# A change to a kernel

A Trainium2 kernel in Tile. Each change is traced through the code before it is run; then its result is given, and at the end why.

## The inputs

From the reference program:

~~~python
D_MODEL = 1024
BATCH = 1
SEQ = 512
DEPTH = 1
CHUNK = 64
HG_HEADS = 8
HG_DK = 64
HG_DV = 64
HG_WIDTH = HG_HEADS * HG_DK
CONV_WIDTH = 512
CONV_K = 3
N_BRANCH = 2
PEER_HEADS = 8
PEER_NKEYS = 128
PEER_N = PEER_NKEYS * PEER_NKEYS
PEER_QDIM = 256
PEER_HALF = PEER_QDIM // 2
PEER_TOPK = 16
PEER_BLOCK = 128
EPS = 1e-6
IN_SPLITS = [HG_WIDTH] * 4 + [CONV_WIDTH] * 3 + [N_BRANCH * D_MODEL]
IN_COLS = sum(IN_SPLITS)
GRID_W = 64
CTX_LEN = 256
N_MIXERS = 2
N_A_LAYERS = (DEPTH + N_MIXERS - 1) // N_MIXERS
N_B_LAYERS = DEPTH // N_MIXERS
POOL_WINDOWS = (2, 4, 8, 16)
POOL_GROUPS = 4
POOL_GROUP_DIM = D_MODEL // POOL_GROUPS
NA_HEADS = 16
NA_HEAD_DIM = D_MODEL // NA_HEADS
WIN_H = 8
WIN_W = 16
COL_BAND = 2 * WIN_W
D_FF = 2816
CONV_W = 3
ADA_CHUNKS = 6
NEG_INF = -1e30
_drawn_inputs = setup_inputs
def setup_inputs(seed=0):
    out = dict(first_inputs(seed))
    for name, value in second_inputs(seed + 1).items():
        if name != "x":
            out[name + "_2"] = value
    return out
def setup_inputs(seed=0):
    import zlib
    import numpy as np
    out = dict(_drawn_inputs(seed))
    spreads = {}
    factors = {'hg_lb_logits': 4.496,
     'hg_out_norm_g': 10.971,
     'norm_final_g': 2.747,
     'mix_pre_g_2': 10.828,
     'mix_post_g_2': 11.461,
     'ffn_pre_g_2': 2.702,
     'ffn_post_g_2': 11.958,
     'ffn_conv_b_2': 7.491,
     'norm_ffn_g': 3.525}
    for name, (base, spread) in spreads.items():
        noise = np.random.default_rng([zlib.crc32(name.encode()), seed]).standard_normal(out[name].shape)
        drawn = base * np.exp(spread * noise) if base else spread * noise
        out[name] = __import__('jax').numpy.asarray(drawn.astype(out[name].dtype))
    for name, factor in factors.items():
        out[name] = (out[name] * factor).astype(out[name].dtype)
    return out
~~~

## The kernel

This version passes the check below. Parts that the changes do not touch are left out, as marked.

~~~python
from contextlib import ExitStack
import concourse.bass as bass
import concourse.tile as tile
from concourse import mybir
from concourse._compat import with_exitstack
F32 = mybir.dt.float32
F32R = mybir.dt.float32r
F16 = mybir.dt.float16
U8 = mybir.dt.uint8
I32 = mybir.dt.int32
U32 = mybir.dt.uint32
AF = mybir.ActivationFunctionType
OP = mybir.AluOpType
AX = mybir.AxisListType
PSUM = bass.MemoryType.PSUM
DRAM = bass.MemoryType.DRAM
P = 128
T = 512
D = 1024
KC = D // P
NT = T // P
EPS = 1e-6
NEG = -3.0e38
NH = 8
TOPK = 16
NFF = 22
NCAND = 112
GRP = 4
WB = 8
SB = 32
TG = 96
ND = T - TG
NEARLY = 64
LAG = 4
RATE_ROUTE = 2
RATE = (0.7, 2.6)
VEC = {}
# ... lines 38 to 46 left out
NVEC = _n
class Weights:
    def __init__(self, nc, pool, sources):
        self.nc, self.pool, self.src = nc, pool, sources
        self.raw, self.parts, self.used = [], [], 0
    def load(self, n):
        while len(self.raw) < min(n, len(self.src)):
            src, k = self.src[len(self.raw)]
            raw = self.pool.tile([P, k, P], F32, name="wraw", tag="wraw", bufs=3)
            self.nc.sync.dma_start(raw, src)
            self.raw.append(raw)
    def split(self, n):
        nc = self.nc
        while len(self.parts) < min(n, len(self.src)):
            i = len(self.parts)
            self.load(i + 1)
            raw, k = self.raw[i], self.src[i][1]
            hi = self.pool.tile([P, k, P], F32R, name="whi", tag="whi", bufs=2)
            nc.scalar.copy(hi, raw)
            lo = self.pool.tile([P, k, P], F32R, name="wlo", tag="wlo", bufs=2)
            nc.gpsimd.tensor_tensor(lo, raw, hi.bitcast(F32), OP.subtract)
            self.parts.append((hi, lo))
            self.raw[i] = None
            self.load(i + 3)
    def get(self):
        self.split(self.used + 1)
        w = self.parts[self.used]
        self.parts[self.used] = None
        self.used += 1
        self.split(self.used + 1)
        return w
@with_exitstack
def block_kernel(ctx, tc, I, out, dbg=None):
    nc = tc.nc
    dbg = dbg or {}
    def dump(name, t):
        if name in dbg:
            nc.sync.dma_start(dbg[name], t)
    cst = ctx.enter_context(tc.tile_pool(name="cst", bufs=1))
    wp = ctx.enter_context(tc.tile_pool(name="wp", bufs=2))
    ps = ctx.enter_context(tc.tile_pool(name="ps", bufs=4, space=PSUM))
    dram = ctx.enter_context(tc.tile_pool(name="dram", bufs=1, space=DRAM))
    ctx.enter_context(tc.manual_schedule())
    HF, HQ, HV, HGATE, CB, CC, CH, GA = 4, 0, 8, 12, 16, 20, 24, 28
    order = [("f", 0), ("q", 0), ("v", 0), ("f", 1), ("q", 1), ("v", 1)]
    order += [(k, c) for c in (0, 1) for k in ("cc", "ch", "cb")]
    order += [("g", 0), ("g", 1)]
    order += [(k, c) for c in (2, 3) for k in ("f", "q", "v")]
    order += [(k, c) for c in (2, 3) for k in ("cc", "ch", "cb")]
    order += [("g", 2), ("g", 3)]
    base = {"f": HF, "q": HQ, "v": HV, "g": HGATE, "cb": CB, "cc": CC, "ch": CH}
    seq = [(I["w_in"][base[k] + c], KC) for k, c in order]
    AHEAD = 3
    gates = [(m, b) for m in range(KC) for b in range(2)]
    seq += [(I["w_in"][GA + 8 * b + m], KC) for m, b in gates[:2 * AHEAD]]
    for m in range(KC):
        seq.append((I["w_br"][m], KC))
        seq += [(I["w_in"][GA + 8 * b + k], KC) for k, b in gates[2 * (m + AHEAD):2 * (m + AHEAD + 1)]]
    seq += [(I["w_out"][m], KC) for m in range(KC)]
    seq += [(I["w_q"][m], KC) for m in range(16)]
    seq += [(I["u"][j], KC) for j in range(P)]
    seq += [(I["w_up"][f + NFF * b], KC) for f in range(NFF) for b in range(2)]
    seq += [(I["w_down"][m][:, k:min(k + KC, NFF)], min(KC, NFF - k)) for m in range(KC)
            for k in range(0, NFF, KC)]
    W = Weights(nc, wp, seq)
    vec = cst.tile([P, NVEC], F32, name="vec")
    nc.sync.dma_start(vec, I["vecs"])
    xa = cst.tile([P, KC, T], F32, name="xa")
    for c in range(0, KC, 2):
        nc.sync.dma_start(xa[:, c:c + 2], I["xT"][:, c:c + 2])
    W.load(2)
    ident = cst.tile([P, P], F32, name="ident")
    nc.sync.dma_start(ident, I["ident"])
    iof = cst.tile([P, P], F32, name="iof")
    nc.sync.dma_start(iof, I["iota"])
    ones = cst.tile([P, P], F32, name="ones")
    nc.vector.memset(ones, 1.0)
    hones = cst.tile([P, P], F32, name="hones")
# ... lines 125 to 127 left out
    mods = cst.tile([P, 48], F32, name="mods")
    cs = cst.tile([P, 8], F32, name="cs")
    def V(name, i, n=1):
        o, w = VEC[name]
        return vec[:, o + i:o + i + n]
    def acc_tile(name="acc"):
        return ps.tile([P, T], F32, name=name, tag="acc", bufs=3)
    def aux_tile(name="aux", shape=None):
        return ps.tile(shape or [P, T], F32, name=name, tag="aux", bufs=5)
    def split(src, hi, lo, lo_engine=None):
        nc.scalar.copy(hi, src)
        (lo_engine or nc.vector).tensor_tensor(lo, src, hi.bitcast(F32), OP.subtract)
    def mm3(acc, w, wc, x, xc, n, first=True, last=True, t0=0):
        hi, lo = w
        xh, xl = x
        acc = acc[:, :T - t0]
        for k in range(n):
            nc.tensor.matmul(acc, hi[:, wc + k], xh[:, xc + k, t0:], start=first and k == 0, stop=False)
            nc.tensor.matmul(acc, hi[:, wc + k], xl[:, xc + k, t0:], start=False, stop=False)
            nc.tensor.matmul(acc, lo[:, wc + k], xh[:, xc + k, t0:], start=False,
                             stop=last and k == n - 1)
    def product(x, t0=0):
        w = W.get()
        acc = acc_tile()
        mm3(acc, w, 0, x, 0, KC, t0=t0)
        return acc
    def inv_rms(ss, pool, n, tag="nrm"):
        ms = pool.tile([P, T], F32, name="ms", tag=tag + "a", bufs=1)
        rc = pool.tile([P, T], F32, name="rc", tag=tag + "c", bufs=1)
        r = pool.tile([P, T], F32, name="r", tag=tag + "r", bufs=1)
# ... lines 158 to 167 left out
    def square(src, pool, scale=1.0):
        sq = pool.tile([P, T], F32, name="sq", tag="sq", bufs=3)
        nc.scalar.activation(sq, src, AF.Square, scale=scale)
        return sq
    def gather_sum(ss, c, sq):
        nc.tensor.matmul(ss, ones, sq, start=c == 0, stop=c == KC - 1)
    later = []
    def flush():
        todo = later[:]
        later.clear()
        for f in todo:
            f()
    with ExitStack() as st:
        pa = st.enter_context(tc.tile_pool(name="pa", bufs=1))
        hh = pa.tile([P, KC, T], F32R, name="hh")
        hl = pa.tile([P, KC, T], F32R, name="hl")
        yah = pa.tile([P, 4, T], F32R, name="yah")
        yal = pa.tile([P, 4, T], F32R, name="yal")
        ybh = pa.tile([P, 4, T], F32R, name="ybh")
        ybl = pa.tile([P, 4, T], F32R, name="ybl")
        h = (hh, hl)
        with tc.tile_pool(name="pn", bufs=1) as pn:
# ... lines 190 to 194 left out
            for c in range(KC):
                t = pn.tile([P, T], F32, name="h", tag="h", bufs=3)
# ... lines 197 to 200 left out
        def gate():
            m, b = gates.pop(0)
            acc = product(h)
            g = pa.tile([P, T], F32, name="gt", tag=f"gt{b}", bufs=AHEAD + 1)
            nc.scalar.activation(g, acc, AF.Sigmoid)
            gt[m, b] = g
        with tc.tile_pool(name="ph", bufs=1) as ph:
            masks = ph.tile([P, 8, P], U8, name="masks")
            mf = ph.tile([P, 8, P], F32, name="mf")
            nc.sync.dma_start(mf, I["masks"])
            nc.vector.tensor_copy(masks, mf)
            lb = ph.tile([P, 4], F32, name="lb")
            lbm = ph.tile([P, 4], F32, name="lbm")
            le = ph.tile([P, 2, 4], F32, name="le")
# ... lines 215 to 226 left out
            for i in range(2):
                kp = ph.tile([P, 2, T], F32, name=f"kp{i}")
                nc.gpsimd.memset(kp[64:, 0], 0.0)
                nc.gpsimd.memset(kp[:64, 1], 0.0)
                pr = ph.tile([P, 2, 10, P], F32, name=f"pr{i}")
# ... lines 232 to 235 left out
            def halves():
                return ((s, slice(64 * s, 64 * s + 64)) for s in range(2))
            def finish(kind, c, acc):
                if kind == "f":
                    sg = ph.tile([P, T], F32, name="sgf", tag="sg", bufs=2)
                    nc.scalar.activation(sg, acc, AF.Sigmoid)
                    f = ph.tile([P, T], F32, name="f", tag="f", bufs=2)
# ... lines 243 to 248 left out
                elif kind == "q":
                    sg = ph.tile([P, T], F32, name="sgq", tag="sg", bufs=2)
                    nc.scalar.activation(sg, acc, AF.Sigmoid)
                    qc = ph.tile([P, T], F32, name="qc", tag="qc", bufs=2)
                    nc.vector.scalar_tensor_tensor(qc, acc, 0.125, sg, op0=OP.mult, op1=OP.mult)
                    qs[c] = qc
                elif kind == "v":
                    vt = ph.tile([P, T], F32, name="vt", tag="vt", bufs=1)
                    nc.scalar.copy(vt, acc)
                    def turn():
                        pv = aux_tile("pv", [P, NT, P])
                        for t in range(NT):
                            nc.tensor.transpose(pv[:, t], vt[:, t * P:(t + 1) * P], ident)
                        v = ph.tile([P, NT, P], F32, name="v", tag="v", bufs=2)
                        nc.scalar.copy(v, pv)
                        vs[c] = v
                    later.append(turn)
                elif kind == "g":
                    sg = ph.tile([P, T], F32, name="sgg", tag="sgg", bufs=2)
# ... lines 268 to 270 left out
                elif kind == "cc":
                    cc = ph.tile([P, T], F32, name="cc", tag="cc", bufs=1)
                    nc.scalar.copy(cc, acc)
                    conv["cc"] = cc
                elif kind == "ch":
                    z = ph.tile([P, T + 2], F32, name="z", tag="z", bufs=1)
                    nc.gpsimd.memset(z[:, 0:2], 0.0)
                    nc.vector.tensor_tensor(z[:, 2:], acc, conv["cc"], OP.mult)
                    y = ph.tile([P, T], F32, name="y", tag="y", bufs=1)
# ... lines 280 to 291 left out
            def hgrn(c):
                qc, tot, kp, pr = qs[c], fs[c], kps[c % 2], prs[c % 2]
                def scores(mi):
                    for s in range(2):
                        sc = aux_tile("sc", [P, NT, P])
                        for t in range(NT):
                            b = slice(t * P, (t + 1) * P)
                            nc.tensor.matmul(sc[:, t], kp[:, s, b], qc[:, b], start=True, stop=True)
                        nc.vector.copy_predicated(
                            pr[:, s, 0:4], masks[:, mi:mi + 1].to_broadcast([P, NT, P]), sc)
                def blocks(pairs, o):
                    for s in range(2):
                        sc = aux_tile("sc", [P, NT, P])
                        for i, (tb, sb) in enumerate(pairs):
                            nc.tensor.matmul(sc[:, i], kp[:, s, sb * P:(sb + 1) * P],
                                             qc[:, tb * P:(tb + 1) * P], start=True, stop=True)
                        nc.scalar.copy(pr[:, s, o:o + len(pairs)], sc[:, :len(pairs)])
# ... lines 309 to 311 left out
                for li in range(9):
# ... lines 313 to 330 left out
                    tot = ph.tile([P, nb], F32, name="tot", tag=f"tot{li}", bufs=2)
                    nc.vector.tensor_tensor(tot, tv[:, :, 0], tv[:, :, 1], OP.mult)
                    yield
                po = aux_tile("po")
# ... lines 335 to 339 left out
                osq = ph.tile([P, T], F32, name="osq", tag="osq", bufs=1)
# ... lines 341 to 351 left out
            def advance():
                for g in gens[:]:
                    if next(g, "end") == "end":
                        gens.remove(g)
                if queue and queue[0] in ready and len(gens) < 2:
                    gens.append(hgrn(queue.pop(0)))
# ... lines 358 to 369 left out
        with tc.tile_pool(name="pm", bufs=1) as pm:
            mh = pm.tile([P, KC, T], F32R, name="mh")
            ml = pm.tile([P, KC, T], F32R, name="ml")
            def ada():
                for n in range(12):
                    a = pm.tile([P, T], F32, name="aacc", tag="aacc", bufs=2)
                    for half in range(2):
                        raw = pm.tile([P, 4, T], F32, name="araw", tag="araw", bufs=3)
# ... lines 378 to 386 left out
                    def columns(n=n, a=a):
                        pt = aux_tile("pt", [P, 4, P])
                        for k in range(4):
                            nc.tensor.transpose(pt[:, k], a[:, k * P:(k + 1) * P], ident)
                        nc.vector.tensor_reduce(mods[:, 4 * n:4 * n + 4], pt, AX.X, OP.add)
# ... lines 392 to 397 left out
            def merge(m, pa_, pb_):
                a, b = gt[m, 0], gt[m, 1]
                nc.vector.tensor_tensor(a, pa_, a, OP.mult)
                nc.vector.tensor_tensor(b, pb_, b, OP.mult)
                nc.gpsimd.tensor_tensor(a, a, b, OP.add)
                def halve():
                    split(a, mh[:, m], ml[:, m])
                later.append(halve)
# ... lines 406 to 437 left out
            r1 = cst.tile([P, T], F32, name="r1")
# ... lines 439 to 443 left out
    wdr = dram.tile([ND // SB, P, P, SB], F32, name="wdr")
    gdr = dram.tile([NEARLY, P, ND], F32, name="gdr")
    u_rows = I["un"]
    v_rows = I["v"].rearrange("j i c d -> (j i) (c d)")
    def top16(v, ix, s):
        nc.vector.max(v[:, 0:8], s)
        nc.vector.max_index(ix[:, 0:8], v[:, 0:8], s)
        nc.vector.match_replace(s, v[:, 0:8], s, NEG)
        nc.vector.max(v[:, 8:16], s)
        nc.vector.max_index(ix[:, 8:16], v[:, 8:16], s)
    with ExitStack() as st:
        pb = st.enter_context(tc.tile_pool(name="pb", bufs=1))
        h2h = pb.tile([P, KC, T], F32R, name="h2h")
        h2l = pb.tile([P, KC, T], F32R, name="h2l")
        ht = pb.tile([P, KC, P], F32, name="ht")
        h2 = (h2h, h2l)
        act = pb.tile([P, P], F32, name="act")
        gg = pb.tile([P, P], F32, name="gg")
        iu = pb.tile([P, P], I32, name="iu")
        iv = pb.tile([P, P], I32, name="iv")
        ot = pb.tile([P, D], F32, name="ot")
        nc.gpsimd.memset(ot, 0.0)
        pe = st.enter_context(tc.tile_pool(name="pe", bufs=1))
        st2 = ExitStack()
        pt_ = st2.enter_context(tc.tile_pool(name="pt", bufs=1))
        tops = [pt_.tile([P, 16, 16], F32, name=f"tv{t}") for t in range(NT)]
        topi = [pt_.tile([P, 16, 16], U32, name=f"ti{t}") for t in range(NT)]
        iot = pt_.tile([P, P, WB], F16, name="iot")
        iot16 = pt_.tile([P, TOPK, TOPK], F16, name="iot16")
        with tc.tile_pool(name="pq", bufs=1) as pq:
            keys = pq.tile([P, 16, P], F32, name="keys")
            nc.sync.dma_start(keys, I["keys"])
            hs = []
            for c in range(KC):
                t = pq.tile([P, T], F32, name=f"h{c}")
# ... lines 479 to 482 left out
            def rows_of_h():
                for b in range(2):
                    pht = aux_tile("pht", [P, 4, P])
                    for k in range(4):
                        nc.tensor.transpose(pht[:, k], hs[4 * b + k][:, :P], ident)
                    nc.scalar.copy(ht[:, 4 * b:4 * b + 4], pht)
                nc.vector.tensor_copy(iot, iof[:, :, None].to_broadcast([P, P, WB]))
                nc.vector.tensor_copy(iot16, iof[:, :TOPK, None].to_broadcast([P, TOPK, TOPK]))
            later.append(rows_of_h)
            for m in range(16):
                acc = product(h2)
                flush()
                q = pq.tile([P, T], F32, name="q", tag="q", bufs=2)
                nc.scalar.copy(q, acc)
                def score(m=m, q=q):
                    psc = aux_tile("psc", [P, NT, P])
                    for t in range(NT):
                        nc.tensor.matmul(psc[:, t], q[:, t * P:(t + 1) * P], keys[:, m],
                                         start=True, stop=True)
                    s = pq.tile([P, NT, P], F32, name="s", tag="s", bufs=3)
                    nc.scalar.copy(s, psc)
                    for t in range(NT):
                        top16(tops[t][:, m], topi[t][:, m], s[:, t])
                later.append(score)
            flush()
        rows, fetched = [], [0]
        def fetch():
            n = fetched[0]
            fetched[0] += 1
            if n >= LAG and n - LAG < 2 * P:
                b, k = divmod(n - LAG, P)
                x = rows[n - LAG]
                rows[n - LAG] = None
                if b == 0:
                    nc.vector.scalar_tensor_tensor(
                        x, x, 1.0, ht.rearrange("p c d -> p (c d)")[:TG],
                        op0=OP.mult, op1=OP.mult, accum_out=act[:TG, k:k + 1])
                    if k == P - 1:
                        nc.scalar.activation(act[:TG], act[:TG], AF.Gelu)
                        nc.vector.tensor_tensor(act[:TG], act[:TG], gg[:TG], OP.mult)
                else:
                    nc.vector.scalar_tensor_tensor(ot[:TG], x, act[:TG, k:k + 1], ot[:TG],
                                                   op0=OP.mult, op1=OP.add)
            if n < 2 * P:
                b, k = divmod(n, P)
                x = pe.tile([P, D], F32, name="rows", tag="rows", bufs=LAG)[:TG]
                nc.gpsimd.indirect_dma_start(
                    out=x, out_offset=None, in_=v_rows if b else u_rows,
                    in_offset=bass.IndirectOffsetOnAxis(ap=(iv if b else iu)[:TG, k:k + 1], axis=0))
                rows.append(x)
        credit = [0.0]
        def fetches(rate):
            credit[0] += rate
            while credit[0] >= 1 and fetched[0] < 2 * P + LAG:
                credit[0] -= 1
                fetch()
        def product1():
            acc = product(h2, TG)
            g = pe.tile([P, ND], F32, name="ga", tag="ga", bufs=3)
            nc.scalar.activation(g, acc[:, :ND], AF.Gelu)
            return g
        def route(pool):
            def sb(name, shape, dt=F32, bufs=1):
                return pool.tile(shape, dt, name=name, tag=name, bufs=bufs)
            for t in range(NT):
# ... lines 548 to 552 left out
                for o, a0, na, nb in ((0, 0, 4, 16), (64, 4, 12, 4)):
                    nc.vector.tensor_tensor(
                        cand[:, :, o:o + na * nb].rearrange("p h (a b) -> p h a b", b=nb),
                        vv[:, :, 0, a0:a0 + na, None].to_broadcast([P, NH, na, nb]),
                        vv[:, :, 1, None, :nb].to_broadcast([P, NH, na, nb]), OP.add)
                yield
                ts = sb("ts", [P, NH, 16])
                pos = sb("pos", [P, NH, 16], U32)
                for hd in range(NH):
                    top16(ts[:, hd], pos[:, hd], cand[:, hd])
                    if hd % 2:
                        yield
                g = sb("g", [P, NH, 16])
                nc.vector.tensor_tensor(g, ts, ts[:, :, 0:1].to_broadcast([P, NH, 16]), OP.subtract)
                nc.scalar.activation(g, g, AF.Exp)
                ab = sb("ab", [P, 2, NH, 16], U32)
# ... lines 569 to 575 left out
                nc.vector.tensor_scalar(ab2[:, 0], ab2[:, 0], 2, None, op0=OP.logical_shift_right)
                nc.vector.tensor_scalar(ab2[:, 0], ab2[:, 0], 12, None, op0=OP.subtract)
                for i in range(2):
                    nc.vector.copy_predicated(ab[:, i], big, ab2[:, i])
                abf = sb("abf", [P, 2, NH, 16], F16)
                nc.vector.tensor_copy(abf, ab)
                yield
                four = sb("four", [P, 4, P])
                ixv = ixf.rearrange("p (h two) k -> p h two k", two=2)
                for i in range(2):
                    eq = sb("eq", [P, NH, 16, 16], F16)
                    nc.vector.tensor_tensor(eq, iot16[:, None].to_broadcast([P, NH, 16, 16]),
                                            abf[:, i, :, None, :].to_broadcast([P, NH, 16, 16]),
                                            OP.is_equal)
                    nc.vector.tensor_tensor(
                        eq, eq, ixv[:, :, i, :, None].to_broadcast([P, NH, 16, 16]), OP.mult)
                    n = 16
                    while n > 2:
                        n //= 2
                        nc.vector.tensor_tensor(eq[:, :, :n], eq[:, :, :n], eq[:, :, n:2 * n], OP.add)
                    nc.vector.tensor_tensor(four[:, i].rearrange("p (h k) -> p h k", k=16),
                                            eq[:, :, 0], eq[:, :, 1], OP.add)
                    yield
                sm = sb("sm", [P, NH])
                nc.vector.tensor_reduce(sm, g, AX.X, OP.add)
                nc.vector.reciprocal(sm, sm)
                nc.vector.tensor_tensor(g, g, sm[:, :, None].to_broadcast([P, NH, 16]), OP.mult)
                gf = g.rearrange("p h k -> p (h k)")
                if t == 0:
                    nc.vector.tensor_copy(gg, gf)
                    nc.vector.scalar_tensor_tensor(iu, four[:, 0], float(P), four[:, 1],
                                                   op0=OP.mult, op1=OP.add)
                    nc.vector.scalar_tensor_tensor(iv, four[:, 1], float(P), four[:, 0],
                                                   op0=OP.mult, op1=OP.add)
                gh = sb("gh", [P, P], F16)
                nc.vector.tensor_scalar(gh, gf, 16384.0, None, op0=OP.mult)
                nc.vector.tensor_copy(four[:, 2], gh)
                nc.vector.scalar_tensor_tensor(four[:, 3], gf, 16384.0, four[:, 2],
                                               op0=OP.mult, op1=OP.subtract)
                yield
                pt = aux_tile("pt", [P, 4, P])
                for i in range(4):
                    nc.tensor.transpose(pt[:, i], four[:, i], ident)
                ft = sb("ft", [P, 4, P], F16, 2)
                nc.scalar.copy(ft, pt)
                yield
                def spread(u, L, R, Rl, stage):
                    for w in range(0, WB, 4):
                        pw = aux_tile("pw", [P, 4, P])
                        for k in range(4):
                            nc.tensor.matmul(pw[:, k], L[:, :, w + k], R[:, :, w + k],
                                             start=True, stop=False)
                            nc.tensor.matmul(pw[:, k], L[:, :, w + k], Rl[:, :, w + k],
                                             start=False, stop=True)
                        o = u % SB + w
                        nc.scalar.activation(stage[:, :, o:o + 4].rearrange("p j t -> p t j"),
                                             pw, AF.Copy, scale=1.0 / 16384.0)
                    if u % SB == SB - WB:
                        nc.scalar.dma_start(wdr[(t * P + u - TG) // SB], stage)
                prev = None
                for u in range(max(0, TG - t * P), P, WB):
                    if u % SB == 0:
                        stage = sb("stage", [P, P, SB], F32, 3)
                    def row(i):
                        return ft[:, i, None, u:u + WB].to_broadcast([P, P, WB])
                    L = sb("L", [P, P, WB], F16, 2)
                    R = sb("R", [P, P, WB], F16, 2)
                    Rl = sb("Rl", [P, P, WB], F16, 2)
                    nc.vector.tensor_tensor(R, iot, row(1), OP.is_equal)
                    (nc.gpsimd if u // WB % 2 else nc.vector).tensor_tensor(Rl, R, row(3), OP.mult)
                    nc.vector.tensor_tensor(L, iot, row(0), OP.is_equal)
                    nc.vector.tensor_tensor(R, R, row(2), OP.mult)
                    if prev:
                        spread(*prev)
                    prev = (u, L, R, Rl, stage)
                    yield
                spread(*prev)
        early = 0
        with tc.tile_pool(name="pr", bufs=1) as pr_:
            steps = route(pr_)
            live = True
            while live:
                if early < NEARLY:
                    g = product1()
                    nc.scalar.dma_start(gdr[early], g)
                    early += 1
                flush()
                for _ in range(RATE_ROUTE):
                    live = live and next(steps, "end") != "end"
        st2.close()
        pd = st.enter_context(tc.tile_pool(name="pd", bufs=1))
        NG = P // GRP
        wts, vraw, vsp, hid, loaded = {}, {}, {}, {}, {}
        def load_early(j):
            if j < early:
                loaded[j] = pe.tile([P, ND], F32, name="gr", tag="ga", bufs=3)
                nc.sync.dma_start(loaded[j], gdr[j])
        def load_gates(g):
            if g < NG:
                wts[g] = pd.tile([P, ND // SB, GRP, SB], F32, name="wt", tag="wt", bufs=2)
                nc.sync.dma_start(wts[g], wdr[:, :, GRP * g:GRP * g + GRP].rearrange("b i j t -> i b j t"))
        def load_v(j):
            g, i = divmod(j, GRP)
            if i == 0:
                vraw[g] = pd.tile([P, GRP, KC, P], F32, name="vraw", tag="vraw", bufs=2)
            nc.sync.dma_start(vraw[g][:, i], I["v"][j])
        def split_v(g, q):
            if 0 <= g < NG:
                src = vraw[g][:, :, 2 * q:2 * q + 2]
                vh = pd.tile([P, GRP, 2, P], F32R, name="vh", tag="vh", bufs=2)
                vl = pd.tile([P, GRP, 2, P], F32R, name="vl", tag="vl", bufs=2)
                split(src, vh, vl, nc.gpsimd)
                vsp[g, q] = vh, vl
        def hidden(j):
            g, i = divmod(j, GRP)
            a = loaded.pop(j) if j < early else product1()
            av = a.rearrange("p (b t) -> p b t", t=SB)
            nc.vector.tensor_tensor(av, av, wts[g][:, :, i], OP.mult)
            xh = pd.tile([P, ND], F32R, name="xh", tag="xh", bufs=2 * GRP)
            xl = pd.tile([P, ND], F32R, name="xl", tag="xl", bufs=2 * GRP)
            split(a, xh, xl)
            hid[j] = xh, xl
        def product2(g, q):
            vh, vl = vsp.pop((g, q))
            for m in (2 * q, 2 * q + 1):
                po = aux_tile("po2")[:, :ND]
                for i in range(GRP):
                    xh, xl = hid[GRP * g + i]
                    nc.tensor.matmul(po, vh[:, i, m % 2], xh, start=i == 0, stop=False)
                    nc.tensor.matmul(po, vh[:, i, m % 2], xl, start=False, stop=False)
                    nc.tensor.matmul(po, vl[:, i, m % 2], xh, start=False, stop=i == GRP - 1)
                nc.vector.tensor_tensor(xa[:, m, TG:], po, xa[:, m, TG:], OP.add)
                done(g, m)
        def done(g, m):
            if g < NG - 1:
                return
            sq, sq3 = square(xa[:, m], pd), square(xa[:, m], pd, V("norm_final_g", m))
            def add(m=m, sq=sq, sq3=sq3):
                gather_sum(ss, m, sq)
                gather_sum(ss3, m, sq3)
            flush()
            later.append(add)
        load_gates(0)
        load_early(0)
        load_early(1)
        for j in range(P + GRP):
            g, q = divmod(j, GRP)
            if j < P:
                load_v(j)
                load_early(j + 2)
                if q == 1:
                    load_gates(g + 1)
                hidden(j)
                fetches(RATE[j >= early])
            elif j == P:
                ss, ss3 = aux_tile("ss"), aux_tile("ss3")
            if g:
                product2(g - 1, q)
            g1, q1 = divmod(j + 1, GRP)
            split_v(g1 - 1, q1)
            if j == P - 1:
                while fetched[0] < 2 * P + LAG:
                    fetch()
                for b in range(2):
                    pot = aux_tile("pot", [P, 4, P])
                    for c in range(4):
                        nc.tensor.transpose(pot[:, c, :TG], ot[:TG, (4 * b + c) * P:(4 * b + c + 1) * P],
                                            ident[:TG, :TG])
                    nc.vector.tensor_tensor(xa[:, 4 * b:4 * b + 4, :TG], pot[:, :, :TG],
# ... lines 745 to 747 left out
    with ExitStack() as st:
        p2 = st.enter_context(tc.tile_pool(name="p2", bufs=1))
        rf = inv_rms(ss, p2, D, "nf")
        r3 = p2.tile([P, T], F32, name="r3")
# ... lines 752 to 755 left out
        def col(name):
            return p2.tile([P, KC], F32, name=name)
        def m_(i):
            return mods[:, 8 * i:8 * i + 8]
# ... lines 760 to 766 left out
        with tc.tile_pool(name="pp", bufs=1) as pp:
            edge = pp.tile([P, 4, 2, 8], F32, name="edge")
            nc.sync.dma_start(edge, I["edge"])
            pw = []
            for i in range(2):
                raw = pp.tile([P, KC, P], F32, name=f"pwr{i}")
                nc.sync.dma_start(raw, I["pool_w"][i])
                wh = pp.tile([P, KC, P], F32R, name=f"pwh{i}")
                wl = pp.tile([P, KC, P], F32R, name=f"pwl{i}")
                split(raw, wh, wl, nc.gpsimd)
                pw.append((wh, wl))
            yp = pp.tile([P, KC, T], F32, name="yp")
            W_ = T + 16
            ssy = aux_tile("ssy")
            us = []
            for i in range(4):
                u = pp.tile([P, W_], F32, name=f"u{i}")
# ... lines 784 to 787 left out
            def window(g):
# ... lines 789 to 796 left out
                for k in range(2):
                    c = 2 * g + k
                    s, n, h_ = us[c % 4], W_, 1
                    while h_ < w:
                        n -= h_
                        s2 = pp.tile([P, W_], F32, name="s2", tag=f"s{h_}{k}", bufs=2)
# ... lines 803 to 806 left out
            def mix(g):
                w = 2 << g
                dh = pp.tile([P, 2, T], F32R, name="dh", tag="dh", bufs=2)
                dl = pp.tile([P, 2, T], F32R, name="dl", tag="dl", bufs=2)
                for k in (1, 0):
# ... lines 812 to 817 left out
                    d = pp.tile([P, T], F32, name="d", tag="d", bufs=2)
# ... lines 819 to 849 left out
        pz = st.enter_context(tc.tile_pool(name="pz", bufs=1))
        ah = pz.tile([P, NFF, T], F32R, name="ah")
        al = pz.tile([P, NFF, T], F32R, name="al")
        with tc.tile_pool(name="pf", bufs=1) as pf:
            uh = pf.tile([P, KC, T], F32R, name="uh")
            ul = pf.tile([P, KC, T], F32R, name="ul")
            for c in range(KC):
                u = pf.tile([P, T], F32, name="u2", tag="u2", bufs=3)
# ... lines 858 to 863 left out
            for f in range(NFF):
                hv = []
                for b in range(2):
                    i = f + NFF * b
                    acc = product((uh, ul))
                    hb = pf.tile([P, T], F32, name="hf", tag=f"hf{b}", bufs=2)
# ... lines 870 to 881 left out
        with tc.tile_pool(name="pg", bufs=1) as pg:
            fo = pg.tile([P, KC, T], F32, name="fo")
# ... lines 884 to 900 left out
def _layout(x):
    import numpy as np
    f = lambda n: np.asarray(x[n])
    def cols(a):
        return a.reshape(-1, P).T
    def tiles(w):
        k, m = w.shape
        return w.reshape(k // P, P, m // P, P).transpose(2, 1, 0, 3)
# ... lines 909 to 917 left out
    a = {
# ... lines 919 to 926 left out
        "w_in": tiles(f("w_in")[0]),
        "w_br": np.concatenate([tiles(f("w_branch_hg")[0]), tiles(f("w_branch_conv")[0])], axis=2),
        "w_out": tiles(f("w_out")[0]),
        "w_q": tiles(f("peer_w_query")[0]),
        "keys": np.stack([f("peer_keys1")[0], f("peer_keys2")[0]], axis=1).reshape(16, P, P).transpose(2, 0, 1),
        "u": f("peer_u")[0].reshape(P, P, KC, P).transpose(1, 3, 2, 0),
        "un": f("peer_u")[0],
        "v": f("peer_v")[0].reshape(P, P, KC, P).transpose(1, 0, 2, 3),
        "ada_w": f("ada_w_2")[0].reshape(KC, P, 12, T).transpose(2, 1, 0, 3),
        "pool_w": pw.reshape(4, 2, P, 2, P).transpose(2, 0, 3, 1, 4).reshape(P, 2, 8, P).transpose(1, 0, 2, 3),
        "w_up": tiles(up),
        "w_down": tiles(f("ffn_w_down_2")[0]),
        "ident": np.eye(P, dtype=np.float32),
        "iota": np.tile(np.arange(P, dtype=np.float32), (P, 1)),
        "masks": np.stack(masks, axis=1).astype(np.float32),
        "edge": np.tile(np.stack([np.stack([e[:8], e[-8:]]) for e in edge])[None], (P, 1, 1, 1)),
    }
    return {n: np.ascontiguousarray(v) for n, v in a.items()}
def kernel(**inputs):
# ... lines 946 to 950 left out
    I = {n: nc.dram_tensor("in_" + n, a.shape, mybir.dt.from_np(a.dtype), kind="ExternalInput").ap()
         for n, a in arrays.items()}
    out = nc.dram_tensor("out", (P, KC, T), F32, kind="ExternalOutput").ap()
# ... lines 954 to 959 left out
~~~

## The check

Each version is built for the chip and then run in the instruction-level simulator with its race detector on. The run must end, and the outputs must be finite and agree with the reference within bounds. A version can fail by a data race, a semaphore race, a deadlock, NaN or inf, wrong values, a read of memory that it has not written, or a refusal by the build. The simulator fills memory that was never written with NaN and refuses most reads of bytes that still belong to an earlier tile. Tile gives a tile its slot at its first write; tiles of one tag take their slots in the order in which the code first writes them, while other ready work may be reordered; a deadlock over slots is found when the kernel is built.

## Change 1, to the kernel above

~~~diff
--- before.py
+++ after.py
@@ -22,18 +22,20 @@
 EPS = 1e-6
 NEG = -3.0e38
 NH = 8
-TOPK = 16
 NFF = 22
 NCAND = 112
-GRP = 4
+GRP = 8
+WG = 4
 WB = 8
 SB = 32
+RAW = 3
 TG = 96
 ND = T - TG
-NEARLY = 64
+NEARLY = 72
 LAG = 4
-RATE_ROUTE = 2
-RATE = (0.7, 2.6)
+STEP = 4.2
+RATE = (0, 0.6, 3.2)
+DV = (0, 2, 4)
 VEC = {}
 _n = 0
 for _name, _w in (
@@ -51,8 +53,8 @@
         self.raw, self.parts, self.used = [], [], 0
     def load(self, n):
         while len(self.raw) < min(n, len(self.src)):
-            src, k = self.src[len(self.raw)]
-            raw = self.pool.tile([P, k, P], F32, name="wraw", tag="wraw", bufs=3)
+            src, k, _ = self.src[len(self.raw)]
+            raw = self.pool.tile([P, k, P], F32, name="wraw", tag="wraw", bufs=RAW)
             self.nc.sync.dma_start(raw, src)
             self.raw.append(raw)
     def split(self, n):
@@ -60,14 +62,16 @@
         while len(self.parts) < min(n, len(self.src)):
             i = len(self.parts)
             self.load(i + 1)
-            raw, k = self.raw[i], self.src[i][1]
+            raw, (_, k, dv) = self.raw[i], self.src[i]
             hi = self.pool.tile([P, k, P], F32R, name="whi", tag="whi", bufs=2)
             nc.scalar.copy(hi, raw)
             lo = self.pool.tile([P, k, P], F32R, name="wlo", tag="wlo", bufs=2)
-            nc.gpsimd.tensor_tensor(lo, raw, hi.bitcast(F32), OP.subtract)
+            for e, a, b in ((nc.gpsimd, 0, k - dv), (nc.vector, k - dv, k)):
+                if a < b:
+                    e.tensor_tensor(lo[:, a:b], raw[:, a:b], hi[:, a:b].bitcast(F32), OP.subtract)
             self.parts.append((hi, lo))
             self.raw[i] = None
-            self.load(i + 3)
+            self.load(i + RAW)
     def get(self):
         self.split(self.used + 1)
         w = self.parts[self.used]
@@ -95,19 +99,37 @@
     order += [(k, c) for c in (2, 3) for k in ("cc", "ch", "cb")]
     order += [("g", 2), ("g", 3)]
     base = {"f": HF, "q": HQ, "v": HV, "g": HGATE, "cb": CB, "cc": CC, "ch": CH}
-    seq = [(I["w_in"][base[k] + c], KC) for k, c in order]
     AHEAD = 3
     gates = [(m, b) for m in range(KC) for b in range(2)]
-    seq += [(I["w_in"][GA + 8 * b + m], KC) for m, b in gates[:2 * AHEAD]]
+    seq = []
+    def use(src, k=KC, dv=0):
+        seq.append((src, k, dv))
+    for k, c in order:
+        use(I["w_in"][base[k] + c])
+    for m, b in gates[:2 * AHEAD]:
+        use(I["w_in"][GA + 8 * b + m])
     for m in range(KC):
-        seq.append((I["w_br"][m], KC))
-        seq += [(I["w_in"][GA + 8 * b + k], KC) for k, b in gates[2 * (m + AHEAD):2 * (m + AHEAD + 1)]]
-    seq += [(I["w_out"][m], KC) for m in range(KC)]
-    seq += [(I["w_q"][m], KC) for m in range(16)]
-    seq += [(I["u"][j], KC) for j in range(P)]
-    seq += [(I["w_up"][f + NFF * b], KC) for f in range(NFF) for b in range(2)]
-    seq += [(I["w_down"][m][:, k:min(k + KC, NFF)], min(KC, NFF - k)) for m in range(KC)
-            for k in range(0, NFF, KC)]
+        use(I["w_br"][m])
+        for k, b in gates[2 * (m + AHEAD):2 * (m + AHEAD + 1)]:
+            use(I["w_in"][GA + 8 * b + k])
+    for m in range(KC):
+        use(I["w_out"][m])
+    for m in range(16):
+        use(I["w_q"][m])
+    for j in range(NEARLY):
+        use(I["u"][j], dv=DV[0])
+    for j in range(P + GRP):
+        if NEARLY <= j < P:
+            use(I["u"][j], dv=DV[2])
+        if j >= GRP:
+            use(I["v"][j // GRP - 1, j % GRP], dv=DV[2] if NEARLY <= j < P else DV[1])
+    for f in range(NFF):
+        for b in range(2):
+            use(I["w_up"][f + NFF * b])
+    for m in range(KC):
+        for k in range(0, NFF, KC):
+            n = min(KC, NFF - k)
+            use(I["w_down"][m][:, k:k + n], n)
     W = Weights(nc, wp, seq)
     vec = cst.tile([P, NVEC], F32, name="vec")
     nc.sync.dma_start(vec, I["vecs"])
@@ -443,8 +465,9 @@
             nc.vector.tensor_tensor(mods, mods, V("ada_b", 0, 48), OP.add)
     wdr = dram.tile([ND // SB, P, P, SB], F32, name="wdr")
     gdr = dram.tile([NEARLY, P, ND], F32, name="gdr")
+    assert (T - TG) % SB == 0
     u_rows = I["un"]
-    v_rows = I["v"].rearrange("j i c d -> (j i) (c d)")
+    v_rows = I["vn"]
     def top16(v, ix, s):
         nc.vector.max(v[:, 0:8], s)
         nc.vector.max_index(ix[:, 0:8], v[:, 0:8], s)
@@ -460,7 +483,6 @@
         act = pb.tile([P, P], F32, name="act")
         gg = pb.tile([P, P], F32, name="gg")
         iu = pb.tile([P, P], I32, name="iu")
-        iv = pb.tile([P, P], I32, name="iv")
         ot = pb.tile([P, D], F32, name="ot")
         nc.gpsimd.memset(ot, 0.0)
         pe = st.enter_context(tc.tile_pool(name="pe", bufs=1))
@@ -469,7 +491,7 @@
         tops = [pt_.tile([P, 16, 16], F32, name=f"tv{t}") for t in range(NT)]
         topi = [pt_.tile([P, 16, 16], U32, name=f"ti{t}") for t in range(NT)]
         iot = pt_.tile([P, P, WB], F16, name="iot")
-        iot16 = pt_.tile([P, TOPK, TOPK], F16, name="iot16")
+        iot16 = pt_.tile([P, 16, 16], F16, name="iot16")
         with tc.tile_pool(name="pq", bufs=1) as pq:
             keys = pq.tile([P, 16, P], F32, name="keys")
             nc.sync.dma_start(keys, I["keys"])
@@ -487,7 +509,7 @@
                         nc.tensor.transpose(pht[:, k], hs[4 * b + k][:, :P], ident)
                     nc.scalar.copy(ht[:, 4 * b:4 * b + 4], pht)
                 nc.vector.tensor_copy(iot, iof[:, :, None].to_broadcast([P, P, WB]))
-                nc.vector.tensor_copy(iot16, iof[:, :TOPK, None].to_broadcast([P, TOPK, TOPK]))
+                nc.vector.tensor_copy(iot16, iof[:, :16, None].to_broadcast([P, 16, 16]))
             later.append(rows_of_h)
             for m in range(16):
                 acc = product(h2)
@@ -528,7 +550,7 @@
                 x = pe.tile([P, D], F32, name="rows", tag="rows", bufs=LAG)[:TG]
                 nc.gpsimd.indirect_dma_start(
                     out=x, out_offset=None, in_=v_rows if b else u_rows,
-                    in_offset=bass.IndirectOffsetOnAxis(ap=(iv if b else iu)[:TG, k:k + 1], axis=0))
+                    in_offset=bass.IndirectOffsetOnAxis(ap=iu[:TG, k:k + 1], axis=0))
                 rows.append(x)
         credit = [0.0]
         def fetches(rate):
@@ -555,13 +577,13 @@
                         cand[:, :, o:o + na * nb].rearrange("p h (a b) -> p h a b", b=nb),
                         vv[:, :, 0, a0:a0 + na, None].to_broadcast([P, NH, na, nb]),
                         vv[:, :, 1, None, :nb].to_broadcast([P, NH, na, nb]), OP.add)
-                yield
+                yield 2.5
                 ts = sb("ts", [P, NH, 16])
                 pos = sb("pos", [P, NH, 16], U32)
                 for hd in range(NH):
                     top16(ts[:, hd], pos[:, hd], cand[:, hd])
                     if hd % 2:
-                        yield
+                        yield 3.0
                 g = sb("g", [P, NH, 16])
                 nc.vector.tensor_tensor(g, ts, ts[:, :, 0:1].to_broadcast([P, NH, 16]), OP.subtract)
                 nc.scalar.activation(g, g, AF.Exp)
@@ -579,7 +601,7 @@
                     nc.vector.copy_predicated(ab[:, i], big, ab2[:, i])
                 abf = sb("abf", [P, 2, NH, 16], F16)
                 nc.vector.tensor_copy(abf, ab)
-                yield
+                yield 2.5
                 four = sb("four", [P, 4, P])
                 ixv = ixf.rearrange("p (h two) k -> p h two k", two=2)
                 for i in range(2):
@@ -595,7 +617,7 @@
                         nc.vector.tensor_tensor(eq[:, :, :n], eq[:, :, :n], eq[:, :, n:2 * n], OP.add)
                     nc.vector.tensor_tensor(four[:, i].rearrange("p (h k) -> p h k", k=16),
                                             eq[:, :, 0], eq[:, :, 1], OP.add)
-                    yield
+                    yield 5.3
                 sm = sb("sm", [P, NH])
                 nc.vector.tensor_reduce(sm, g, AX.X, OP.add)
                 nc.vector.reciprocal(sm, sm)
@@ -605,21 +627,24 @@
                     nc.vector.tensor_copy(gg, gf)
                     nc.vector.scalar_tensor_tensor(iu, four[:, 0], float(P), four[:, 1],
                                                    op0=OP.mult, op1=OP.add)
-                    nc.vector.scalar_tensor_tensor(iv, four[:, 1], float(P), four[:, 0],
-                                                   op0=OP.mult, op1=OP.add)
                 gh = sb("gh", [P, P], F16)
                 nc.vector.tensor_scalar(gh, gf, 16384.0, None, op0=OP.mult)
                 nc.vector.tensor_copy(four[:, 2], gh)
                 nc.vector.scalar_tensor_tensor(four[:, 3], gf, 16384.0, four[:, 2],
                                                op0=OP.mult, op1=OP.subtract)
-                yield
-                pt = aux_tile("pt", [P, 4, P])
-                for i in range(4):
-                    nc.tensor.transpose(pt[:, i], four[:, i], ident)
+                yield 1.7
                 ft = sb("ft", [P, 4, P], F16, 2)
-                nc.scalar.copy(ft, pt)
-                yield
-                def spread(u, L, R, Rl, stage):
+                def turn(four=four, ft=ft):
+                    pt = aux_tile("pt", [P, 4, P])
+                    for i in range(4):
+                        nc.tensor.transpose(pt[:, i], four[:, i], ident)
+                    nc.scalar.copy(ft, pt)
+                first = max(0, TG - t * P)
+                if first == P:
+                    continue
+                later.append(turn)
+                yield 3.0
+                def spread(t, u, L, R, Rl, stage):
                     for w in range(0, WB, 4):
                         pw = aux_tile("pw", [P, 4, P])
                         for k in range(4):
@@ -632,8 +657,7 @@
                                              pw, AF.Copy, scale=1.0 / 16384.0)
                     if u % SB == SB - WB:
                         nc.scalar.dma_start(wdr[(t * P + u - TG) // SB], stage)
-                prev = None
-                for u in range(max(0, TG - t * P), P, WB):
+                for u in range(first, P, WB):
                     if u % SB == 0:
                         stage = sb("stage", [P, P, SB], F32, 3)
                     def row(i):
@@ -642,98 +666,91 @@
                     R = sb("R", [P, P, WB], F16, 2)
                     Rl = sb("Rl", [P, P, WB], F16, 2)
                     nc.vector.tensor_tensor(R, iot, row(1), OP.is_equal)
-                    (nc.gpsimd if u // WB % 2 else nc.vector).tensor_tensor(Rl, R, row(3), OP.mult)
+                    nc.vector.tensor_tensor(Rl, R, row(3), OP.mult)
                     nc.vector.tensor_tensor(L, iot, row(0), OP.is_equal)
                     nc.vector.tensor_tensor(R, R, row(2), OP.mult)
-                    if prev:
-                        spread(*prev)
-                    prev = (u, L, R, Rl, stage)
-                    yield
-                spread(*prev)
-        early = 0
+                    later.append(lambda t=t, u=u, L=L, R=R, Rl=Rl, stage=stage:
+                                 spread(t, u, L, R, Rl, stage))
+                    yield 2.6
+        def spill(j):
+            g = product1()
+            nc.scalar.dma_start(gdr[j], g)
         with tc.tile_pool(name="pr", bufs=1) as pr_:
-            steps = route(pr_)
-            live = True
-            while live:
-                if early < NEARLY:
-                    g = product1()
-                    nc.scalar.dma_start(gdr[early], g)
-                    early += 1
+            steps, spare, live = route(pr_), 0.0, True
+            for j in range(NEARLY - GRP):
+                spill(j)
                 flush()
-                for _ in range(RATE_ROUTE):
-                    live = live and next(steps, "end") != "end"
+                spare += STEP
+                while live and (spare > 0 or j == NEARLY - GRP - 1):
+                    cost = next(steps, None)
+                    live = cost is not None
+                    spare -= cost or 0.0
+                    if not live:
+                        print("routed by", j)
+                fetches(RATE[0])
+            flush()
         st2.close()
         pd = st.enter_context(tc.tile_pool(name="pd", bufs=1))
         NG = P // GRP
-        wts, vraw, vsp, hid, loaded = {}, {}, {}, {}, {}
+        wts, hid, loaded = {}, {}, {}
         def load_early(j):
-            if j < early:
-                loaded[j] = pe.tile([P, ND], F32, name="gr", tag="ga", bufs=3)
+            if j < NEARLY:
+                loaded[j] = pe.tile([P, ND], F32, name="gr", tag="gr", bufs=3)
                 nc.sync.dma_start(loaded[j], gdr[j])
         def load_gates(g):
-            if g < NG:
-                wts[g] = pd.tile([P, ND // SB, GRP, SB], F32, name="wt", tag="wt", bufs=2)
-                nc.sync.dma_start(wts[g], wdr[:, :, GRP * g:GRP * g + GRP].rearrange("b i j t -> i b j t"))
-        def load_v(j):
-            g, i = divmod(j, GRP)
-            if i == 0:
-                vraw[g] = pd.tile([P, GRP, KC, P], F32, name="vraw", tag="vraw", bufs=2)
-            nc.sync.dma_start(vraw[g][:, i], I["v"][j])
-        def split_v(g, q):
-            if 0 <= g < NG:
-                src = vraw[g][:, :, 2 * q:2 * q + 2]
-                vh = pd.tile([P, GRP, 2, P], F32R, name="vh", tag="vh", bufs=2)
-                vl = pd.tile([P, GRP, 2, P], F32R, name="vl", tag="vl", bufs=2)
-                split(src, vh, vl, nc.gpsimd)
-                vsp[g, q] = vh, vl
-        def hidden(j):
-            g, i = divmod(j, GRP)
-            a = loaded.pop(j) if j < early else product1()
+            if g < P // WG:
+                wts[g] = pd.tile([P, ND // SB, WG, SB], F32, name="wt", tag="wt", bufs=2)
+                nc.sync.dma_start(wts[g], wdr[:, :, WG * g:WG * g + WG].rearrange("b i j t -> i b j t"))
+        def hidden(j, a):
             av = a.rearrange("p (b t) -> p b t", t=SB)
-            nc.vector.tensor_tensor(av, av, wts[g][:, :, i], OP.mult)
+            nc.vector.tensor_tensor(av, av, wts[j // WG][:, :, j % WG], OP.mult)
             xh = pd.tile([P, ND], F32R, name="xh", tag="xh", bufs=2 * GRP)
             xl = pd.tile([P, ND], F32R, name="xl", tag="xl", bufs=2 * GRP)
             split(a, xh, xl)
             hid[j] = xh, xl
-        def product2(g, q):
-            vh, vl = vsp.pop((g, q))
-            for m in (2 * q, 2 * q + 1):
-                po = aux_tile("po2")[:, :ND]
-                for i in range(GRP):
-                    xh, xl = hid[GRP * g + i]
-                    nc.tensor.matmul(po, vh[:, i, m % 2], xh, start=i == 0, stop=False)
-                    nc.tensor.matmul(po, vh[:, i, m % 2], xl, start=False, stop=False)
-                    nc.tensor.matmul(po, vl[:, i, m % 2], xh, start=False, stop=i == GRP - 1)
-                nc.vector.tensor_tensor(xa[:, m, TG:], po, xa[:, m, TG:], OP.add)
-                done(g, m)
-        def done(g, m):
-            if g < NG - 1:
-                return
+        def product2(g, m):
+            vh, vl = W.get()
+            po = aux_tile("po2")[:, :ND]
+            for i in range(GRP):
+                xh, xl = hid[GRP * g + i]
+                nc.tensor.matmul(po, vh[:, i], xh, start=i == 0, stop=False)
+                nc.tensor.matmul(po, vh[:, i], xl, start=False, stop=False)
+                nc.tensor.matmul(po, vl[:, i], xh, start=False, stop=i == GRP - 1)
+            return po
+        def done(m):
             sq, sq3 = square(xa[:, m], pd), square(xa[:, m], pd, V("norm_final_g", m))
             def add(m=m, sq=sq, sq3=sq3):
                 gather_sum(ss, m, sq)
                 gather_sum(ss3, m, sq3)
-            flush()
             later.append(add)
         load_gates(0)
         load_early(0)
         load_early(1)
         for j in range(P + GRP):
             g, q = divmod(j, GRP)
+            a = None
+            if j < GRP:
+                spill(NEARLY - GRP + j)
             if j < P:
-                load_v(j)
                 load_early(j + 2)
-                if q == 1:
-                    load_gates(g + 1)
-                hidden(j)
-                fetches(RATE[j >= early])
+                if j % WG == 1:
+                    load_gates(j // WG + 1)
+                a = loaded.pop(j) if j < NEARLY else product1()
+                if j >= GRP:
+                    fetches(RATE[1 + (j >= NEARLY)])
             elif j == P:
                 ss, ss3 = aux_tile("ss"), aux_tile("ss3")
             if g:
-                product2(g - 1, q)
-            g1, q1 = divmod(j + 1, GRP)
-            split_v(g1 - 1, q1)
+                po = product2(g - 1, q)
+                flush()
+            if a is not None:
+                hidden(j, a)
+            if g:
+                nc.vector.tensor_tensor(xa[:, q, TG:], po, xa[:, q, TG:], OP.add)
+                if g == NG:
+                    done(q)
             if j == P - 1:
+                print("fetched", fetched[0])
                 while fetched[0] < 2 * P + LAG:
                     fetch()
                 for b in range(2):
@@ -931,7 +948,8 @@
         "keys": np.stack([f("peer_keys1")[0], f("peer_keys2")[0]], axis=1).reshape(16, P, P).transpose(2, 0, 1),
         "u": f("peer_u")[0].reshape(P, P, KC, P).transpose(1, 3, 2, 0),
         "un": f("peer_u")[0],
-        "v": f("peer_v")[0].reshape(P, P, KC, P).transpose(1, 0, 2, 3),
+        "v": f("peer_v")[0].reshape(P, P // GRP, GRP, KC, P).transpose(1, 3, 0, 2, 4),
+        "vn": f("peer_v")[0],
         "ada_w": f("ada_w_2")[0].reshape(KC, P, 12, T).transpose(2, 1, 0, 3),
         "pool_w": pw.reshape(4, 2, P, 2, P).transpose(2, 0, 3, 1, 4).reshape(P, 2, 8, P).transpose(1, 0, 2, 3),
         "w_up": tiles(up),
~~~

### Trace

1. Hunks in order.
 - Constants: GRP 4→8, WG 4, RAW 3, NEARLY 72, STEP 4.2, new RATE and DV; TOPK goes.
 - `Weights`: source triples; the `lo` subtraction is cut between gpsimd and vector on `wlo`.
 - `seq` is rebuilt with `use`; v tiles join the `wraw/whi/wlo` stream.
 - `v_rows` becomes `I["vn"]`; `iv` is gone; `iot16` keeps its shape.
 - `route`: yields carry costs; `turn` (transposes into `pt`, copy into `ft`) and `spread` go into `later`; the `Rl` product is always on vector.
 - The early loop has 64 trips, with `spare` deciding how many route steps run.
 - Main loop: tag `gr`, `wt` by WG, `hidden(j, a)`, `product2(g, m)` from `W.get()`, last 8 spills for j<8.
 - `_layout`: `v` re-laid, `vn` added.

2. Split of the weights. With dv=0 the ranges are gpsimd 0..8 and vector 8..8, and the latter is skipped. With dv=2 they are 0..6 and 6..8; with dv=4, 0..4 and 4..8. For the short w_down piece k=6 and dv=0, giving 0..6. All of `lo` is written, and every operand is in SBUF, legal for both engines. Closed.

3. Stream order against `get` calls. The early loop takes u[0..63] and main j=0..7 takes u[64..71], together `for j in range(NEARLY)`. At j=8..71 only `product2` takes a tile: v[0,0] at j=8, v[7,7] at j=71. At j=72 `product1` takes u[72], then `product2` takes v[8,0]. At j=135 the tile is v[15,7]. `seq` has the same order.

4. Layout of v. `reshape(P, 16, 8, KC, P).transpose(1,3,0,2,4)` gives [g, m, i, r, d]; `I["v"][g, m]` is [128, 8, 128], the shape of `wraw`. `vh[:, i]` pairs with `hid[8*g+i]`, and q runs 0..7 as m. For the gathered rows, the old index `iv` = b*128+a named row (j,i) of the transposed table, which is row a*128+b of `peer_v`. That is `iu` into `vn`. Closed.

5. Early gates through DRAM. Does a load of `gdr[j]` precede its spill? At main j=0, `load_early(2)` follows spills 0..63; `gdr[64]` is spilled at j=0 and loaded at j=62; `gdr[71]` is spilled at j=7 and loaded at j=69. Closed.

6. Slots of xh/xl: 16. At j=16, `product2(1,0)` comes before `hidden(16)`, whose slot belonged to j=0; group 0's last reader was `product2(0,7)` at j=15. The slot is free. For `wt`, index 2 is loaded at j=5 and takes index 0's slot, last read at j=3.

7. Space in the route phase, in bytes. cst about 21300 (xa 16384, r1 2048, four 512 tiles, mods, cs, vec). wp 7*4096=28672. pb 32768+4096+1536+4096=42496. pe 16384+4992+4992=26368. pt 4096+4096+2048+512=10752. pr: stage 49152, L/R/Rl 12288, eq 4096, cand 3584, and about 10016 for the rest, 79136. The sum is about 208724 against about 208 KiB. The printed part fits with about 4 KiB spare; vec and some route tiles are in omitted lines, so the total is not exact. In the main phase pd holds 13312+53248+6144 and the sum is lower.

8. The deferred `turn`. Before the change, `nc.scalar.copy(ft, pt)` was issued inside the generator ahead of the `u` loop. Now `later.append(turn)`, `yield 3.0`, and the next segment issues `nc.vector.tensor_tensor(R, iot, row(1), OP.is_equal)`, with `row` reading `ft`. Is there always a `flush()` between the two segments? The trip is `spill(j)`, `flush()`, `spare += STEP`, then `while live and (spare > 0 ...)` with `next(steps, None)`. No flush is inside the while, and `product1` has none. So the two must fall in different trips. A segment that begins at cumulative cost C runs in trip floor(C/4.2).

9. t=0. Costs up to the turn segment: 2.5 + 4*3.0 + 2.5 + 5.3 + 5.3 + 1.7 = 29.3. Trip 6 has budget 29.4, so the turn segment runs there and leaves spare at 29.4-32.3 = -2.9. Trip 7 flushes first, writing `ft`, and only then is the `u=96` segment run. This tile is good. `first` = 96, so four segments of 2.6 follow: t=0 totals 29.3+3.0+10.4 = 42.7.

10. t=1. Starts are 42.7, 45.2, 48.2, 51.2, 54.2, 57.2, 59.7, 65.0, 70.3. Trip 16 has budget 71.4: the segment at 70.3 runs, costs 1.7, and leaves spare at 71.4-72.0 = -0.6. Trip 17: `flush()` runs with this turn not yet queued; spare becomes 3.6. The turn segment runs, appends `turn`, and yields 3.0, leaving 0.6. Since 0.6 > 0, `next` is called again: `u=0` issues R, Rl, L and R again, reading `row(1)`, `row(3)`, `row(0)`, `row(2)` of the new `ft`. `turn` is issued only in trip 18. The margin of 0.6 is beyond rounding error.

11. Could omitted lines of route alter the sum? A bare `yield` there would return None and make `live` false, ending routing; the diff changes none there. With only the printed costs, the count stands. For t=2 the turn starts at 145.9, remainder 3.1, and for t=3 at 219.8, remainder 1.4; both exceed 1.2 and are flushed in time. One tile is enough for the fault.

12. What does the early read meet? `ft` has two slots in `pr`; t=0 wrote one, and t=1's tile has no writer earlier in program order. Tracked dependencies follow the order of issue, so nothing makes the vector read wait for the later copy. The bytes are unwritten or foreign to this tile.

13. Deferred `spread`: at most two 2.6 segments fit in a trip, and each trip flushes, so L/R/Rl with two slots keep up. `po` for j≥8 is read after `hidden`, within five aux banks. No further fault.

14. Weighing: layout, stream order, slots and space hold. The certain fault is the read of t=1's `ft` in trip 17 ahead of its first write, fixed by the Python order on every schedule. The forecast is a refused read of unwritten memory; a builder complaint about a tile without a writer, or NaN further on, are the lesser possibilities.

Verdict before the run: it reads memory that it has not written, or goes out of bounds (chance of passing: 5 in 100).

### Result

The version read memory that it had not written, or went out of bounds.

~~~text
RuntimeError: Attempt to read data for sbuf tensor ft_5328 (id: 607) accessed memory that's potentially conflicting with
  - h4_3429 (line 500, id: 409)
~~~

## Trying a fix

Step 10 found it: in trip 17 the `u=0` reads of t=1's `ft` precede the deferred `turn`. The refused read of `ft_5328` (id 607) matches; `h4_3429`, with line 500 and id 409, is the earlier tile whose bytes still lie there.

~~~diff
--- before.py
+++ after.py
@@ -645,4 +645,5 @@
                 later.append(turn)
                 yield 3.0
+                flush()
                 def spread(t, u, L, R, Rl, stage):
                     for w in range(0, WB, 4):
~~~

The generator now empties `later` before the first `row` read, so `ft` is written first whatever the costs. If a trip already flushed `turn`, the call does nothing. No tile is added and `spare` is unchanged, so routing still ends at 264.4 of 268.8. At most two `spread` calls wait at once, matching two L/R/Rl slots. The main loop has not yet run in this version; a second fault hidden there is the remaining risk. Chance of passing: 87 in 100.

The patched version passed the check.

The run confirms that a `flush()` ahead of the first `row` read is enough in the simulator; the patched version was not run on a chip. It does not show which `ft` the refused read touched: t=1 rests on the printed costs. The patch cures the fault. It gives up, for t=1, the product that would have come between queueing `turn` and issuing it. By the code, ending the trip in the `while` once `turn` is queued would also do.

## Why change 1 failed

The deciding rule comes from the code and the check: `ft` has to be written in issue order before it is read, and queueing a function in `later` issues nothing. The kernel before the change issued the copy inside the generator, ahead of the `u` loop. A chip would be harmed too (not run): the code orders no write before that read, so the masks and gates would be built from stale bytes.

The trace in hindsight. Steps 8 to 10 decided it, and their arithmetic holds on a recount. The turns of t=2 and t=3 end past their budgets of 147.0 and 222.6, so by the printed costs t=1 is the only tile hit.

Step 4 is false in "gives [g, m, i, r, d]": `transpose(1, 3, 0, 2, 4)` gives [g, m, r, i, d], and that order matches the [128, 8, 128] tile with rows on partitions. Its conclusion holds.

Step 12 left open whether the bytes were "unwritten or foreign"; the message shows that they belonged to an earlier tile. Step 11 rested on left-out route lines, and step 7 partly did. The pass of the patched version bears out the conclusions on layout, stream order, slots and space.

To carry over. When a tile's write is moved into a deferred queue while its readers stay in a generator, check that a flush falls between the queueing of the write and the first read. If a budget decides how many segments run per trip, run its arithmetic for every tile, because t=0 here is safe and t=1 is not.
